# A change to a kernel

A Trainium2 kernel in Tile. Each change is traced through the code before it is run; then its result is given, and at the end why.

## The inputs

From the reference program:

~~~python
D_MODEL = 1024
BATCH = 1
SEQ = 512
DEPTH = 1
MIX_WIDTH = D_MODEL
ATTN_WIDTH = MIX_WIDTH // 2
SSM_WIDTH = MIX_WIDTH - ATTN_WIDTH
HEAD_DIM = 64
N_HEADS = ATTN_WIDTH // HEAD_DIM
DILATED_BRANCHES = ((128, 1), (512, 4), (2048, 16))
BLOCK = 128
SSM_GROUP = 16
N_SSM_GROUPS = SSM_WIDTH // SSM_GROUP
STATE_DIM = 64
D_FF = 2816
IN_WIDTH = 3 * ATTN_WIDTH + SSM_WIDTH
NORM_EPS = 1e-6
DT_MIN = 1e-3
DT_MAX = 1e-1
kernel_name = "hybrid_dilated_alibi_attn_s5_macaron_layer"
_drawn_inputs = setup_inputs
def setup_inputs(seed: int = 0) -> dict:
    key = jax.random.key(seed)
    ks = jax.random.split(key, 24)
    f32 = jnp.float32
    L = DEPTH
    def nrm(k, shape, scale):
        return jax.random.normal(k, shape, f32) * scale
    def gain(k):
        return 1.0 + 0.05 * jax.random.normal(k, (L, D_MODEL), f32)
    n_idx = jnp.arange(STATE_DIM, dtype=f32)
    a_re = -0.5 + 0.01 * jax.random.normal(ks[9], (L, N_SSM_GROUPS, STATE_DIM), f32)
    a_im = math.pi * n_idx + 0.01 * jax.random.normal(ks[10], (L, N_SSM_GROUPS, STATE_DIM), f32)
    log_dt = jax.random.uniform(ks[11], (L, N_SSM_GROUPS), f32,
                                math.log(DT_MIN), math.log(DT_MAX))
    return {
        "x": jax.random.normal(ks[0], (BATCH, SEQ, D_MODEL), f32),
        "ffn1_pre_g": gain(ks[1]),
        "ffn1_w_in": nrm(ks[2], (L, D_MODEL, 2 * D_FF), D_MODEL ** -0.5),
        "ffn1_w_out": nrm(ks[3], (L, D_FF, D_MODEL), D_FF ** -0.5),
        "ffn1_post_g": gain(ks[4]),
        "mix_pre_g": gain(ks[5]),
        "w_mix_in": nrm(ks[6], (L, D_MODEL, IN_WIDTH), D_MODEL ** -0.5),
        "a_re": a_re,
        "a_im": a_im,
        "log_dt": log_dt,
        "b_re": nrm(ks[12], (L, N_SSM_GROUPS, STATE_DIM, SSM_GROUP), (2 * SSM_GROUP) ** -0.5),
        "b_im": nrm(ks[13], (L, N_SSM_GROUPS, STATE_DIM, SSM_GROUP), (2 * SSM_GROUP) ** -0.5),
        "c_re": nrm(ks[14], (L, N_SSM_GROUPS, SSM_GROUP, STATE_DIM), (2 * STATE_DIM) ** -0.5),
        "c_im": nrm(ks[15], (L, N_SSM_GROUPS, SSM_GROUP, STATE_DIM), (2 * STATE_DIM) ** -0.5),
        "d_skip": nrm(ks[16], (L, SSM_WIDTH), 1.0),
        "w_glu": nrm(ks[17], (L, SSM_WIDTH, SSM_WIDTH), SSM_WIDTH ** -0.5),
        "b_glu": nrm(ks[18], (L, SSM_WIDTH), 0.01),
        "w_mix_out": nrm(ks[19], (L, MIX_WIDTH, D_MODEL), MIX_WIDTH ** -0.5),
        "mix_post_g": gain(ks[20]),
        "ffn2_pre_g": gain(ks[21]),
        "ffn2_w_in": nrm(ks[22], (L, D_MODEL, 2 * D_FF), D_MODEL ** -0.5),
        "ffn2_w_out": nrm(ks[23], (L, D_FF, D_MODEL), D_FF ** -0.5),
        "ffn2_post_g": gain(ks[7]),
    }
def setup_inputs(seed=0):
    import zlib
    import numpy as np
    out = dict(_drawn_inputs(seed))
    spreads = {}
    factors = {'a_re': 64.0,
     'b_re': 2.797,
     'b_im': 2.776,
     'c_re': 2.782,
     'c_im': 2.766,
     'b_glu': 23.458,
     'ffn2_post_g': 3.628}
    for name, (base, spread) in spreads.items():
        noise = np.random.default_rng([zlib.crc32(name.encode()), seed]).standard_normal(out[name].shape)
        drawn = base * np.exp(spread * noise) if base else spread * noise
        out[name] = __import__('jax').numpy.asarray(drawn.astype(out[name].dtype))
    for name, factor in factors.items():
        out[name] = (out[name] * factor).astype(out[name].dtype)
    return out
~~~

## The kernel

This version passes the check below. Parts that the changes do not touch are left out, as marked.

~~~python
import math
from contextlib import ExitStack
import concourse.bass as bass
import concourse.tile as tile
from concourse import mybir
from concourse.masks import make_identity
F32 = mybir.dt.float32
F32R = mybir.dt.float32r
I32 = mybir.dt.int32
AF = mybir.ActivationFunctionType
ALU = mybir.AluOpType
AX = mybir.AxisListType
PSUM = bass.MemoryType.PSUM
DRAM = bass.MemoryType.DRAM
P = 128
S = 512
D = 1024
KD = D // P
FF = 2816
NF = FF // P
FMAIN = ((0, 7), (7, 7), (14, 4))
NT = 4
FLAST = ((0, 6), (6, 6), (12, 6))
QOFF = (0, 128, 384, 768, 1280)
RING = 8
HT = S // 2
H = 8
E = 64
NP = 16
T = 4
NCH = S // T
SC = 8
SI = NCH // SC
EPS = 1e-6
BIG = 1e30
class Layer:
    def __init__(self, ctx, tc, a):
        self.tc, self.nc, self.a = tc, tc.nc, a
        pool = lambda n, b, **k: ctx.enter_context(tc.tile_pool(name=n, bufs=b, **k))
        self.cst = pool("cst", 1)
        self.big = pool("big", 6)
        self.wp = pool("wp", 2)
        self.tp = pool("tp", 4)
        self.sp = pool("sp", 2)
        self.ps = pool("ps", 8, space=PSUM)
        self.dr = pool("dr", 1, space=DRAM)
        nc = self.nc
        self.ident = self.cst.tile([P, P], F32, name="ident")
        make_identity(nc, self.ident)
        self.ones = self.cst.tile([P, 2], F32, name="ones")
        nc.vector.memset(self.ones, 1.0)
        self.mhalf = self.cst.tile([P, 4], F32, name="mhalf")
        nc.scalar.activation(out=self.mhalf, in_=self.ones[:, :1].to_broadcast([P, 4]), func=AF.Copy, scale=-0.5)
        self.sm = self.cst.tile([P, 52], F32, name="sm")
        self.gh = self.cst.tile([P, 52], F32, name="gh")
    def g(self, i, k, half=False):
        return (self.gh if half else self.sm)[:, 8 * i + k:8 * i + k + 1]
    def b16(self, name, dt=F32):
        return self.big.tile([P, KD, S], dt, name=name, tag="b16")
    def ktiles(self, name, dt=F32):
        t = self.b16(name, dt)
        f = lambda k: t[:, k]
        f.pair = lambda s: t[:, s]
        return f
    def bank(self, name):
        return self.ps.tile([P, S], F32, name=name, tag="bank")
    def tmp(self, name, dt=F32):
        return self.tp.tile([P, S], dt, name=name, tag="tmp")
    def wtiles(self, n, into=None):
        raw = self.wp.tile([P, 1024], F32, name="wraw", tag="wraw", bufs=3)
        if into is None:
            into = [self.wp.tile([P, 1024], F32R, name=t, tag=t, bufs=4) for t in ("whi", "wlo")]
        return [t[:, :n] for t in (raw, *into)]
    def wsplit(self, raw, hi, lo, pool=False, fix=lambda i: i):
        fix(self.nc.scalar.copy(out=hi, in_=raw))
        eng = self.nc.gpsimd if pool else self.nc.vector
        fix(eng.tensor_tensor(out=lo, in0=raw, in1=hi.bitcast(F32), op=ALU.subtract))
    def load(self, src, shape, into=None, pool=False):
        raw, hi, lo = self.wtiles(shape[0] * shape[1], into)
        self.nc.sync.dma_start(out=raw, in_=src)
        self.wsplit(raw, hi, lo, pool)
        v = lambda t: t.rearrange("p (k m) -> p k m", m=shape[1])
        return v(hi), v(lo)
    def tail_weights(self, pool):
        self.tw = [pool.tile([P, KD * NT * P], F32R, name="tw", tag=f"tw{i}", bufs=1) for i in range(2)]
    def load_tail(self, src, c, pool):
        sl = slice(c * 2 * NT * P, (c + 1) * 2 * NT * P)
        self.load(src[c], (2 * NT, P), [t[:, sl] for t in self.tw], pool)
    def fix(self, i):
        return self.tc.keep_in_program_order(i)
    def dma(self, **k):
        return self.fix(self.nc.sync.dma_start(**k))
    def mm(self, *a, fixed=True, **k):
        i = self.nc.tensor.matmul(*a, **k)
        if fixed:
            self.fix(i)
    def mm3(self, out, lh, ll, rh, rl, first, last, fixed=True):
        self.mm(out, lhsT=lh, rhs=rh, start=first, stop=False, fixed=fixed)
        self.mm(out, lhsT=lh, rhs=rl, start=False, stop=False, fixed=fixed)
        self.mm(out, lhsT=ll, rhs=rh, start=False, stop=last, fixed=fixed)
    def mmk(self, o, w, xh, xl, fixed=True, hooks={}):
        for k in range(KD):
            self.mm3(o, w[0][:, k], w[1][:, k], xh(k), xl(k), k == 0, k == KD - 1, fixed)
            if k in hooks:
                hooks[k]()
    def split(self, hi, lo, src, scale=None, fix=lambda i: i):
        nc = self.nc
        if scale is None:
            nc.scalar.copy(out=hi, in_=src)
            nc.vector.tensor_tensor(out=lo, in0=src, in1=hi.bitcast(F32), op=ALU.subtract)
        else:
            fix(nc.scalar.activation(out=hi, in_=src, func=AF.Copy, scale=scale))
            fix(nc.vector.scalar_tensor_tensor(out=lo, in0=src, scalar=scale, in1=hi.bitcast(F32),
                                               op0=ALU.mult, op1=ALU.subtract))
    def sq_acc(self, acc, src, first, eng=None, fix=lambda i: i):
        nc = self.nc
        t = acc
        if not first:
            t = self.tmp("sq")[:, :src.shape[-1]]
        fix(nc.scalar.activation(out=t, in_=src, func=AF.Square))
        if not first:
            i = (eng or nc.vector).tensor_tensor(out=acc, in0=acc, in1=t, op=ALU.add)
            if eng is nc.gpsimd:
                self.fix(i)
    def fold(self, acc, eng, fix):
        fix(eng.tensor_tensor(out=acc[:, :HT], in0=acc[:, :HT], in1=acc[:, HT:], op=ALU.add))
    def rstd(self, acc, y4, r, h0=0, h1=4, folded=False):
        nc = self.nc
        n = h1 - h0
        y = y4[:, h0:h1]
        def sums(more=(), fix=lambda i: i, fixp=None):
            st = self.bank("st")
            if folded and not more:
                self.fold(acc, nc.gpsimd, fixp or fix)
            t = [acc[:, 0 if folded else h0 * P:], *more]
            for i, ti in enumerate(t):
                for b in range(n):
                    self.mm(st[:, 2 * b:2 * b + 2], lhsT=ti[:, b * P:(b + 1) * P], rhs=self.ones,
                            start=i == 0 and b == 0, stop=i == len(t) - 1 and b == n - 1)
            v = self.sp.tile([P, 4], F32, name="nv", tag="nv")[:, :n]
            fix(nc.vector.tensor_scalar(out=v, in0=st[:, 0:2 * n:2], scalar1=1.0 / D, scalar2=EPS,
                                        op0=ALU.mult, op1=ALU.add))
            (fixp or fix)(nc.gpsimd.tensor_tensor(out=y, in0=v, in1=self.mhalf[:, :n], op=ALU.pow))
        def spread(fix=lambda i: i):
            rp = self.bank("rp")
            for b in range(n):
                self.mm(rp[:, b * P:(b + 1) * P], lhsT=y[:, b:b + 1].to_broadcast([P, P]),
                        rhs=self.ident, start=True, stop=True)
            if r is not None:
                fix(nc.scalar.copy(out=r[:, h0 * P:h1 * P], in_=rp[:, :n * P]))
            return rp[:, :n * P]
        return sums, spread
    def rtiles(self):
        return (self.cst.tile([P, 4], F32, name="r4", tag="r4", bufs=2),
                self.cst.tile([P, S], F32, name="rs", tag="rstd", bufs=2))
    def acct(self):
        return self.cst.tile([P, S], F32, name="acc", tag="acc", bufs=3)
# ... lines 158 to 206 left out
    def boundary(self, y, tail, ipost, half, inext, chunks):
# ... lines 208 to 213 left out
        n4, nr = self.rtiles()
        o = [self.bank("first") for _ in w]
        p4 = self.sp.tile([P, 4], F32, name="p4", tag="p4")
        bank, acc = [None], [self.acct(), self.acct()]
# ... lines 218 to 220 left out
        def product(h, m):
            if m % 2 == 0 or m == 7:
                bank[0] = self.bank("yt").rearrange("p (m t) -> p m t", m=2)
            b = bank[0][:, m % 2 if m < 6 else 0]
            for k in range(NT):
                th, tl = tail(k)
                self.mm3(b, tw[0][:, m, k], tw[1][:, m, k], th[:, hs[h]], tl[:, hs[h]], k == 0, k == NT - 1)
            return bank[0]
        def gather(h, m, n, b, fix=lambda i: i):
            ym = y.pair(slice(m, m + n))[:, :, hs[h]]
            fix(nc.vector.tensor_tensor(out=ym, in0=b[:, :n], in1=ym, op=ALU.add))
        def squares(h, m, n, eng, fix=lambda i: i):
            m2 = slice(m % 2, m % 2 + n)
            t = (acc[h] if m == 0 else self.tmp("sq")).rearrange("p (m t) -> p m t", m=2)[:, m2]
            fix(nc.scalar.activation(out=t, in_=y.pair(slice(m, m + n))[:, :, hs[h]], func=AF.Square))
            if m and eng:
                ac = acc[h].rearrange("p (m t) -> p m t", m=2)[:, m2]
                (fix if eng is V else fx)(eng.tensor_tensor(out=ac, in0=ac, in1=t, op=ALU.add))
            return t.rearrange("p m t -> p (m t)")
        def prep(h, k, fix=lambda i: i):
            t = y(k)[:, hs[h]]
            xk = self.x(k)[:, hs[h]]
            fix(nc.vector.scalar_tensor_tensor(out=t, in0=t, scalar=self.g(ipost, k, half), in1=rr[h],
                                               op0=ALU.mult, op1=ALU.mult))
            fix(nc.vector.tensor_tensor(out=xk, in0=t, in1=xk, op=ALU.add))
            self.split(xh(k)[:, hs[h]], xl(k)[:, hs[h]], xk, self.g(inext, k), fix)
            self.sq_acc(acc2[:, hs[h]], xk, k == 0, nc.gpsimd)
        def begin(h, k, only=None):
            for i in range(len(w)) if only is None else (only,):
                self.mm3(o[i][:, hs[h]], w[i][0][:, k], w[i][1][:, k], xh(k)[:, hs[h]], xl(k)[:, hs[h]],
                         k == 0, k == KD - 1)
        V, G, fx = nc.vector, nc.gpsimd, self.fix
# ... lines 253 to 296 left out
    def ffn_chunks(self, w_in):
        return [w_in[c] for c in (0, NF, 1, NF + 1)]
    def ffn(self, n, first, scope, params):
# ... lines 300 to 304 left out
        o0, _, r, late = first
# ... lines 306 to 311 left out
        step = lambda: next(hook, None)
# ... lines 313 to 317 left out
        def products(f):
            o[f] = []
            for i, c in enumerate((f, NF + f)):
                w = self.ahead.pop(0) if self.ahead else self.load(w_in[c], (KD, P), pool=i == 1)
                b = self.bank("gu")
                self.mmk(b, w, self.xh, self.xl, hooks=between.get((f, i), other[i]))
                o[f].append(b)
        def hidden(f):
            gt, ut = self.tmp("gt"), self.tmp("ut")
            nc.vector.tensor_tensor(out=gt, in0=o[f][0], in1=r, op=ALU.mult)
            nc.scalar.activation(out=gt, in_=gt, func=AF.Silu)
            nc.vector.tensor_tensor(out=ut, in0=o[f][1], in1=r, op=ALU.mult)
            nc.vector.tensor_tensor(out=ut, in0=ut, in1=gt, op=ALU.mult)
            self.split(ah(f % RING), al(f % RING), ut)
        def outp(i):
            f0, nf = FMAIN[i]
            for m in range(KD):
                wh, wl = self.load(w_out[m][:, f0:f0 + nf, :].rearrange("p k m -> p (k m)"), (nf, P), pool=m % 2 == 1)
                b = self.bank("yo")
                for k in range(nf):
                    s = (f0 + k) % RING
                    self.mm3(b, wh[:, k], wl[:, k], ah(s), al(s), k == 0, k == nf - 1)
                if i == 0:
                    nc.scalar.copy(out=y(m), in_=b)
                else:
                    nc.vector.tensor_tensor(out=y(m), in0=b, in1=y(m), op=ALU.add)
# ... lines 344 to 359 left out
        for f in range(NF):
# ... lines 361 to 376 left out
            if f == NF - NT:
# ... lines 378 to 380 left out
                self.tail_weights(scope.enter_context(self.tc.tile_pool(name="bd" + n, bufs=1)))
            if f >= NF - NT:
                self.load_tail(w_tail, f - (NF - NT), f % 2 == 1)
        tail = lambda k: (ah((NF - NT + k) % RING), al((NF - NT + k) % RING))
# ... lines 385 to 388 left out
    def tokens_first(self, scope):
        nc = self.nc
        pool = scope.enter_context(self.tc.tile_pool(name="fin", bufs=1))
        xt = self.ktiles("xt")
        self.xt = lambda b, d: xt(2 * b + d)
        self.gt = pool.tile([P, 2, S], F32, name="gt")
# ... lines 395 to 402 left out
    def finish(self, y, tail):
        nc, V, fx = self.nc, self.nc.vector, self.fix
        tw = [t.rearrange("p (k d c) -> p k d c", k=NT, d=2) for t in self.tw]
        sums = self.sp.tile([P, 4, 2], F32, name="sums", tag="sums")
        rs = self.sp.tile([P, 4], F32, name="rs", tag="rs")
        o, yg = {}, {}
        def product(b, d, k0=0, k1=NT):
            if k0 == 0:
                o[b, d] = self.bank("yt")
            ts = slice(b * P, (b + 1) * P)
            for k in range(k0, k1):
                th, tl = tail(k)
                self.mm3(o[b, d], th[:, ts], tl[:, ts], tw[0][:, k, d], tw[1][:, k, d], k == 0, k == NT - 1)
        def gather(b, d):
            fx(V.tensor_tensor(out=y(b, d), in0=o[b, d], in1=y(b, d), op=ALU.add))
            fx(nc.scalar.activation(out=self.tmp("sq"), in_=y(b, d), func=AF.Square, accum_out=sums[:, b, d:d + 1]))
        def gain(b, d):
            yg[b, d] = self.wp.tile([P, S], F32, name="yg", tag="whi", bufs=4)
            fx(V.tensor_tensor(out=yg[b, d], in0=y(b, d), in1=self.gt[:, d], op=ALU.mult))
        def half_sum(b):
            fx(V.tensor_scalar(out=sums[:, b, :1], in0=sums[:, b, :1], scalar1=4.0 / D, scalar2=4.0 * EPS,
                               op0=ALU.mult, op1=ALU.add))
        def scale(b):
            fx(V.scalar_tensor_tensor(out=sums[:, b, :1], in0=sums[:, b, 1:], scalar=4.0 / D, in1=sums[:, b, :1],
                                      op0=ALU.mult, op1=ALU.add))
            fx(nc.gpsimd.tensor_tensor(out=rs[:, b:b + 1], in0=sums[:, b, :1], in1=self.mhalf[:, :1], op=ALU.pow))
        def final(b, d):
            fx(V.scalar_tensor_tensor(out=yg[b, d], in0=yg[b, d], scalar=rs[:, b:b + 1], in1=self.xt(b, d),
                                      op0=ALU.mult, op1=ALU.add))
            fx((nc.scalar if d else nc.sync).dma_start(
                out=self.a["out"][b * P:(b + 1) * P, d * S:(d + 1) * S], in_=yg[b, d]))
# ... lines 434 to 453 left out
    def ssm_params(self, scope):
        nc, a = self.nc, self.a
        pool, pp = (scope.enter_context(self.tc.tile_pool(name=n, bufs=b)) for n, b in (("prb", 2), ("prm", 1)))
        cnt = [0]
        def new(shape=(NP,), dt=F32, tag=None, bufs=1):
            cnt[0] += 1
            n = tag or f"pp{cnt[0]}"
            return pp.tile([P] + list(shape), dt, name=f"pp{cnt[0]}", tag=n, bufs=bufs)
        V = nc.vector
        tt = lambda o, x, y, op: V.tensor_tensor(out=o, in0=x, in1=y, op=op)
        ts = lambda o, x, s1, s2, o0, o1: V.tensor_scalar(out=o, in0=x, scalar1=s1, scalar2=s2, op0=o0, op1=o1)
        stt = lambda o, x, s, y, o0, o1: V.scalar_tensor_tensor(out=o, in0=x, scalar=s, in1=y, op0=o0, op1=o1)
        MUL, ADD, SUB = ALU.mult, ALU.add, ALU.subtract
        MAGIC = 12582912.0
        ldt, ap, bt, ct = new(), new((2, NP)), new((2, NP, 16)), new((2, NP, 16))
# ... lines 469 to 475 left out
        self.dma(out=ct, in_=a["c_par"])
        def nearest(o, x, scale):
            ts(o, x, scale, MAGIC, MUL, ADD)
            V.tensor_scalar_add(o, o, -MAGIC)
# ... lines 480 to 533 left out
        tt(ab[1][1], e, sn, MUL)
        def cmul(o, x, y, neg_im=False, bc=None):
            shp = [P] + list(o[0].shape[1:])
            t1, t2 = new(shp[1:], tag=f"ct{len(shp)}", bufs=4), new(shp[1:], tag=f"ct{len(shp)}", bufs=4)
# ... lines 538 to 551 left out
        self.pw = self.cst.tile([P, 2, NP, SI], F32, name="pw")
        pw = lambda i: (self.pw[:, 0, :, i], self.pw[:, 1, :, i])
# ... lines 554 to 566 left out
        V.tensor_copy(out=m1[1], in_=ab[1][1])
        den, t0 = new(), new()
# ... lines 569 to 571 left out
        V.reciprocal(out=den, in_=den)
# ... lines 573 to 579 left out
        gb = [pool.tile([P, NP, T, 2, 16], F32, name="gb", tag="b8") for _ in range(2)]
        for q in range(2):
            nc.gpsimd.memset(gb[q], 0.0)
        G = None
        for j in range(T - 1, -1, -1):
            H = tuple(new((NP, 16), tag=f"G{q}", bufs=2) for q in range(2))
            cmul(H, G or (bt[:, 0], bt[:, 1]), ab[1] if G else f, bc=bc16)
            G = H
            yield
            for q in range(2):
                for g in range(2):
                    ps = slice(g * E, (g + 1) * E)
                    nc.scalar.copy(out=gb[q][ps, :, j, g, :], in_=G[q][ps])
            yield
        gbf = [t.rearrange("p n j g c -> p n (j g c)") for t in gb]
        self.w1d = self.dr.tile([P, 2, NP, P], F32, name="w1d")
        self.w2d = self.dr.tile([P, 2, NP, P], F32, name="w2d")
        self.kd = self.dr.tile([32, NP, T, 32], F32, name="kd")
        for q in range(2):
            for n4 in range(0, NP, 4):
                yield
                b = self.bank("w1t")
                for n in range(4):
                    nc.tensor.transpose(b[:, n * P:(n + 1) * P], gbf[q][:, n4 + n], self.ident)
                s = self.tmp("w1s")
                nc.scalar.copy(out=s, in_=b)
                nc.sync.dma_start(out=self.w1d[:, q, n4:n4 + 4].rearrange("p n m -> p (n m)"), in_=s)
        yield
        cz = [new((NP, 2, 16)) for _ in range(2)]
        for q in range(2):
            nc.gpsimd.memset(cz[q], 0.0)
            for g in range(2):
                ps = slice(g * E, (g + 1) * E)
                self.fix(nc.scalar.activation(out=cz[q][ps, :, g, :], in_=ct[ps, q], func=AF.Copy,
                                              scale=1.0 - 2.0 * q))
        czf = [t.rearrange("p n g c -> p n (g c)") for t in cz]
        kt = self.tmp("kt")
        yield
        kb = self.bank("kb")
        for n4 in range(4):
            o = kb[:, n4 * P:(n4 + 1) * P]
            for q in range(2):
                for n in range(4):
                    i = 4 * n4 + n
                    self.mm(o[n * 32:(n + 1) * 32], lhsT=czf[q][:, i], rhs=gbf[q][:, i], start=q == 0, stop=q == 1)
            if n4 == 1:
                yield
        nc.scalar.copy(out=kt, in_=kb)
        yield
        kc = self.bank("kc")
        for n4 in range(4):
            self.fix(nc.tensor.transpose(kc[:, n4 * P:(n4 + 1) * P], kt[:, n4 * P:(n4 + 1) * P], self.ident))
        kf = new((NP, 32))
        self.fix(tt(kf, self.ident[:, 96:P].unsqueeze(1).to_broadcast([P, NP, 32]),
                    dsk.unsqueeze(2).to_broadcast([P, NP, 32]), MUL))
        tt(kf, kc.rearrange("p (n c) -> p n c", c=32), kf, ADD)
        z = [pool.tile([P, NP, T, 2, 16], F32, name="zb", tag="b8") for _ in range(2)]
        for q in range(2):
            nc.gpsimd.memset(z[q], 0.0)
        for d in range(T):
            nc.sync.dma_start(out=self.kd[:, :, d], in_=kf[(T - 1 - d) * 32:(T - d) * 32])
        for t in range(T):
            yield
            w = (new((NP, 16), tag="w2r", bufs=2), new((NP, 16), tag="w2i", bufs=2))
            cmul(w, (ct[:, 0], ct[:, 1]), ab[t + 1], neg_im=True, bc=bc16)
            for q in range(2):
                for g in range(2):
                    ps = slice(g * E, (g + 1) * E)
                    nc.scalar.copy(out=z[q][ps, :, t, g, :], in_=w[q][ps])
        for q in range(2):
            nc.sync.dma_start(out=self.w2d[:, q], in_=z[q].rearrange("p n t g c -> p n (t g c)"))
    def attn_scores(self, ap, hp, qT, kT):
# ... lines 652 to 654 left out
        for _ in range(2):
            b = [self.bank("sc") for _ in range(3)]
            place.append([b[0][:, 384:], b[1][:, :256], b[0][:, :384], b[2]])
        for t in order:
            for i in range(2):
                rows = slice(i * E, i * E + E)
                self.mm(place[i][t], lhsT=qT[rows, t * P:(t + 1) * P], rhs=kT[rows, :(t + 1) * P], start=True, stop=True)
        out = []
        for i in range(2):
            bias = ap.tile([P, S], F32, name="bias", tag="bias", bufs=2)
            nc.sync.dma_start(out=bias, in_=self.a["bias"][2 * hp + i])
            sc = ap.tile([P, 1280], F32, name="sc", tag="sc", bufs=2)
            nm, den, rd = (ap.tile([P, 4], F32, name=n, tag=n, bufs=2) for n in ("nm", "den", "rd"))
            for t in order:
                so = sc[:, QOFF[t]:QOFF[t + 1]]
                nc.vector.tensor_tensor_reduce(out=so, in0=place[i][t], in1=bias[:, 384 - t * P:], scale=1.0,
                                               scalar=3e38, op0=ALU.add, op1=ALU.min, accum_out=nm[:, t:t + 1])
                nc.scalar.activation(out=so, in_=so, func=AF.Exp, bias=nm[:, t:t + 1], scale=-1.0,
                                     accum_out=den[:, t:t + 1])
            nc.vector.reciprocal(out=rd, in_=den)
            for t in range(4):
                so = sc[:, QOFF[t]:QOFF[t + 1]]
                if i == 0:
                    nc.scalar.activation(out=so, in_=so, func=AF.Copy, scale=rd[:, t:t + 1])
                else:
                    nc.vector.tensor_scalar_mul(so, so, rd[:, t:t + 1])
            out.append(sc)
        return out
    def attn_turn(self, ap, sc):
        nc = self.nc
        b = [self.bank("pt") for _ in range(3)]
        pt = ap.tile([P, 1280], F32, name="ptt", tag="ptt", bufs=2)
        place = (0, 512, 1024, 896)
        for kb in (0, 1, 3, 2):
            for t in range(kb, 4):
                i, o = divmod(place[kb] + (t - kb) * P, S)
                c = QOFF[t] + kb * P
                self.fix(nc.tensor.transpose(b[i][:, o:o + P], sc[:, c:c + P], self.ident))
        for i, n in enumerate((512, 512, 256)):
            nc.scalar.copy(out=pt[:, i * S:i * S + n], in_=b[i][:, :n])
        return [pt[:, place[kb]:place[kb] + (4 - kb) * P] for kb in range(4)]
    def attn_values(self, po, pt, vn):
        for kb in range(4):
            for i in range(2):
                self.mm(po[i * E:i * E + E, kb * P:], lhsT=vn[:, kb, i * E:i * E + E], rhs=pt[i][kb],
                        start=kb == 0, stop=kb == 3)
    def mix_chunks(self):
        return [self.a["wmi"][c] for c in range(12, 16)]
    def mix(self, first, scope):
        early = scope.enter_context(ExitStack())
        ap = early.enter_context(self.tc.tile_pool(name="att", bufs=2))
        nc, a, tc = self.nc, self.a, self.tc
        dr = self.dr
        xh, xl = self.xh, self.xl
        o0, r4, r, late = first
        ud = dr.tile([4, P, T, NCH], F32, name="ud")
        def proj(c, hooks={}, w=None):
            w = w or self.load(a["wmi"][c], (KD, P))
            o = self.bank("prj")
            for k in range(KD):
                self.mm3(o, w[0][:, k], w[1][:, k], xh(k), xl(k), k == 0, k == KD - 1)
                if k in hooks:
                    hooks[k]()
                if k == 3 and not hooks:
                    yield
            t = pr[c] = ap.tile([P, S], F32, name="qkvT"[c // 4] + "T", tag="qk", bufs=5)
            if c < 4:
                self.fix(nc.vector.scalar_tensor_tensor(out=t, in0=o, scalar=-0.125, in1=r, op0=ALU.mult, op1=ALU.mult))
            else:
                self.fix(nc.vector.tensor_tensor(out=t, in0=o, in1=r, op=ALU.mult))
            yield
        pr = {}
        um = self.b16("um").rearrange("p (a n) (b c) -> p a (n b) c", a=2, c=P)
        U, M = um[:, 0], um[:, 1]
        self.fix(nc.gpsimd.memset(M, 0.0))
        for j in range(T):
            nc.sync.dma_start(out=M[j * 32:(j + 1) * 32, :, j * 32:],
                              in_=self.kd[:, :, :T - j].rearrange("p n d c -> p n (d c)"))
        for _ in proj(0, {3: late[0], 7: late[1]}):
            pass
        w4 = self.load(a["wmi"][4], (KD, P))
        for m in range(4):
            ut = self.tmp("uT")
            dj = lambda v: v.rearrange("p (c j) -> p j c", j=T)
            nc.vector.tensor_tensor(out=ut.rearrange("p (j c) -> p j c", j=T), in0=dj(o0[m]), in1=dj(r), op=ALU.mult)
            nc.sync.dma_start(out=ud[m].rearrange("p j c -> p (j c)"), in_=ut)
        for j in range(T):
            nc.sync.dma_start(out=U[j * 32:(j + 1) * 32], in_=ud.rearrange("m (n c) j k -> j c (m n) k", c=32)[j])
        w1 = self.b16("w1").rearrange("p (a n) (b c) -> p a (n b) c", a=2, c=P)
        for c in range(2):
            nc.scalar.dma_start(out=w1[:, c], in_=self.w1d[:, c])
        for _ in proj(4, w=w4):
            pass
        def turn_v(hp):
            o = self.bank("vt")
            for b in range(4):
                self.fix(nc.tensor.transpose(o[:, b * P:(b + 1) * P], pr[8 + hp][:, b * P:(b + 1) * P], self.ident))
            vn[hp] = ap.tile([P, 4, P], F32, name="vn", tag="vn", bufs=2)
            nc.scalar.copy(out=vn[hp].rearrange("p b c -> p (b c)"), in_=o)
        Hs = self.b16("Hs").rearrange("p (q n) (b k) -> p q (n b) k", q=2, k=NCH)
        def states(n4):
            for c in range(2):
                b = self.bank("st")
                for n in range(4):
                    self.mm(b[:, n * NCH:(n + 1) * NCH], lhsT=w1[:, c, n4 + n], rhs=U[:, n4 + n], start=True, stop=True)
                nc.scalar.copy(out=Hs[:, c, n4:n4 + 4].rearrange("p n k -> p (n k)"), in_=b)
        def outputs(n4):
            w2 = self.wp.tile([P, 2, 4, P], F32, name="w2", tag="whi", bufs=4)
            nc.sync.dma_start(out=w2, in_=self.w2d[:, :, 4 * n4:4 * n4 + 4])
            b = self.bank("ys")
            for t in range(T):
                ct = slice(t * 32, (t + 1) * 32)
                for q in (None, 0, 1):
                    for n in range(4):
                        i = 4 * n4 + n
                        o = b[n * 32:(n + 1) * 32, t * NCH:(t + 1) * NCH]
                        if q is None:
                            self.mm(o, lhsT=M[:, i, ct], rhs=U[:, i], start=True, stop=False)
                        else:
                            self.mm(o[:, 1:], lhsT=w2[:, q, n, ct], rhs=Hs[:, q, i, :NCH - 1], start=False, stop=q == 1)
            t, z = self.tmp("ge"), zg[:, n4]
            nc.scalar.activation(out=t, in_=b, func=AF.Square)
            nc.vector.scalar_tensor_tensor(out=t, in0=t, scalar=1.0 / 0.044715, in1=b, op0=ALU.add, op1=ALU.mult)
            nc.scalar.activation(out=t, in_=t, func=AF.Tanh, scale=0.044715 * math.sqrt(2.0 / math.pi))
            nc.vector.scalar_tensor_tensor(out=z, in0=t, scalar=1.0, in1=b, op0=ALU.add, op1=ALU.mult)
            self.split(zt[:, n4], zt[:, 4 + n4], z)
        mo = {}
        def out_attn(m, ks=range(4)):
            if m not in mo:
                mo[m] = self.bank("mo"), self.load(a["wmoa"][m], (4, P))
            o, (wh, wl) = mo[m]
            for k in ks:
                self.mm3(o, wh[:, k], wl[:, k], cat[:, k], cat[:, 4 + k], k == 0, k == 3)
            if 3 in ks:
                nc.scalar.copy(out=y(m), in_=o)
        def pieces():
            for c in (1, 5, 8, 2, 6, 9, 3, 7, 10, 11):
                yield from proj(c)
        fill = pieces()
        f = lambda n=1: [next(fill, None) for _ in range(n)]
        vn = {}
        scores = lambda hp: self.attn_scores(ap, hp, pr[hp], pr[4 + hp])
        turn = lambda sc: self.attn_turn(ap, sc)
        def values(hp, pt):
            po = self.bank("pv")
            self.attn_values(po, pt, vn[hp])
            self.split(cat[:, hp], cat[:, 4 + hp], po)
        f()
        sc = scores(0)
        f(3)
        pt = [turn(sc[0])]
        f()
        pt.append(turn(sc[1]))
        sc = scores(1)
        f()
        states(0)
        states(4)
        turn_v(0)
        states(8)
        states(12)
        cat = self.b16("cat", F32R)
        scan = self.scan(ap, Hs)
        def go(n=1):
            for _ in range(n):
                next(scan, None)
        def fg(n=1):
            for _ in range(n):
                f()
                go()
        values(0, pt)
        go(2)
        pt = [turn(sc[0])]
        fg()
        pt.append(turn(sc[1]))
        fg(4)
        for hp in (2, 3):
            sc = scores(hp)
            fg(2)
            turn_v(hp - 1)
            fg()
            values(hp - 1, pt)
            if hp == 2:
                go()
                pt = [turn(sc[0])]
                fg()
                pt.append(turn(sc[1]))
                fg(2)
        go(SC)
        pt = [turn(sc[0]), turn(sc[1])]
        y = self.ktiles("ymix")
        out_attn(0, range(3))
        go(2)
        turn_v(3)
        out_attn(1, range(3))
        go(2)
        values(3, pt)
        out_attn(2, range(3))
        go(100)
        early.close()
        bdm = scope.enter_context(self.tc.tile_pool(name="bdm", bufs=1))
        self.tail_weights(bdm)
        zg = bdm.tile([P, 4, S], F32, name="zg")
        zt = self.b16("zz", F32R)
        tail = lambda c: self.load_tail(a["wmot"], c, True)
        for m in range(3):
            out_attn(m, (3,))
        tail(0)
        for m in range(3, 6):
            out_attn(m)
        tail(1)
        for n4 in range(4):
            outputs(n4)
        st = self.b16("so", F32R)
        so = [st[:, :4], st[:, 4:]]
        def glu(m2):
            wh, wl = self.load(a["wgl"][m2], (8, P), pool=m2 == 0)
            for mm in range(2):
                m = 2 * m2 + mm
                o = self.bank("gl")
                for k in range(4):
                    self.mm3(o, wh[:, 4 * mm + k], wl[:, 4 * mm + k], zt[:, k], zt[:, 4 + k], k == 0, k == 3)
                t = self.tmp("gt")
                nc.scalar.activation(out=t, in_=o, func=AF.Tanh, scale=0.25, bias=self.gh[:, 48 + m:49 + m])
                t2 = self.tmp("go")
                v = lambda w: w.rearrange("p (j c) -> p c j", j=T)
                nc.vector.scalar_tensor_tensor(out=t2.rearrange("p (c j) -> p c j", j=T), in0=v(t), scalar=1.0,
                                               in1=v(zg[:, m]), op0=ALU.add, op1=ALU.mult)
                self.split(so[0][:, m], so[1][:, m], t2, 0.25)
        out_attn(6)
        tail(2)
        glu(0)
        glu(1)
        tail(3)
        out_attn(7)
        return y, lambda i: (so[0][:, i], so[1][:, i])
    def scan(self, ap, Hs):
        tt = lambda o, x, y, op: self.fix(self.nc.vector.tensor_tensor(out=o, in0=x, in1=y, op=op))
        MUL, ADD, SUB = ALU.mult, ALU.add, ALU.subtract
        nb = 4
        h = Hs.rearrange("p q n (s i) -> p q n s i", i=SI)
        pw = self.pw
        def tmp(shape):
            t = ap.tile([P, nb * (SC - 1) * SI], F32, name="sx", tag="scan", bufs=4)
            n = math.prod(shape)
            names = " ".join("abcd"[:len(shape)])
            return t[:, :n].rearrange(f"p ({names}) -> p {names}", **dict(zip("abcd", shape)))
        def step(dst, src, pr, pi, shape):
            full = [2] + shape
            both = lambda v: v.unsqueeze(1).to_broadcast([P] + full)
            t1, t2 = tmp(full), tmp(full)
            tt(t1, both(pr), src, MUL)
            tt(t2, both(pi), src, MUL)
            tt(dst, dst, t1, ADD)
            tt(dst[:, 0], dst[:, 0], t2[:, 1], SUB)
            tt(dst[:, 1], dst[:, 1], t2[:, 0], ADD)
        b1 = lambda v: v.unsqueeze(2).to_broadcast([P, NP, SC])
        for i in range(1, SI):
            step(h[:, :, :, :, i], h[:, :, :, :, i - 1], b1(pw[:, 0, :, 0]), b1(pw[:, 1, :, 0]), [NP, SC])
            yield
        c = ap.tile([P, 2, NP, SC], F32, name="car", tag="car", bufs=1)
        self.fix(self.nc.vector.tensor_copy(out=c, in_=h[:, :, :, :, SI - 1]))
        yield
        for s in range(1, SC):
            step(c[:, :, :, s], c[:, :, :, s - 1], pw[:, 0, :, SI - 1], pw[:, 1, :, SI - 1], [NP])
            yield
        for n in range(0, NP, nb):
            bp = lambda v: v[:, n:n + nb].unsqueeze(2).to_broadcast([P, nb, SC - 1, SI])
            bs = lambda q: c[:, q, n:n + nb, :SC - 1].unsqueeze(3).to_broadcast([P, nb, SC - 1, SI])
            d = h[:, :, n:n + nb, 1:, :]
            for q in range(2):
                t1, t2 = tmp([nb, SC - 1, SI]), tmp([nb, SC - 1, SI])
                tt(t1, bp(pw[:, 0]), bs(q), MUL)
                tt(t2, bp(pw[:, 1]), bs(1 - q), MUL)
                tt(d[:, q], d[:, q], t1, ADD)
                tt(d[:, q], d[:, q], t2, SUB if q == 0 else ADD)
                yield
    def run(self, parts="fmg"):
        a = self.a
        nxt = {"f": (0, self.ffn_chunks(a["w1i"])), "m": (2, self.mix_chunks()), "g": (4, self.ffn_chunks(a["w2i"]))}
        post = {"f": (1, True), "m": (3, False)}
        ipre, chunks = nxt[parts[0]]
        first = self.start(chunks, ipre)
        for p, q in zip(parts, parts[1:] + " "):
            with ExitStack() as scope:
                if p == "m":
                    out = self.mix(first, scope)
                else:
                    out = self.ffn("w1" if p == "f" else "w2", first, scope, p == "f")
                if p != "g":
                    first = self.boundary(*out, *post[p], *nxt[q])
_SHAPES_OUT = (S, D)
def pack(i):
    import numpy as np
    c = np.ascontiguousarray
    mt = lambda w: c(w.reshape(w.shape[0] // P, P, w.shape[1] // P, P).transpose(2, 1, 0, 3))
    gn = lambda v: v.reshape(-1, P).T
    def two(w):
        return c(w[:, :, :-NT]), c(w[:, :, -NT:].reshape(4, 2, P, NT, P).transpose(0, 2, 1, 3, 4)).reshape(4, P, -1)
# ... lines 953 to 955 left out
    o["smalls"] = c(np.concatenate([gn(i[n][0]) for n in (
        "ffn1_pre_g", "ffn1_post_g", "mix_pre_g", "mix_post_g", "ffn2_pre_g", "ffn2_post_g", "b_glu")], 1))
    for n, s in (("w1", "ffn1"), ("w2", "ffn2")):
        o[n + "i"] = mt(i[s + "_w_in"][0]).reshape(2 * NF, P, D)
        o[n + "o"], o[n + "t"] = two(mt(i[s + "_w_out"][0]))
# ... lines 961 to 966 left out
    o["wmi"] = mt(wm).reshape(16, P, D)
    wo, o["wmot"] = two(mt(i["w_mix_out"][0]))
    o["wmoa"] = wo.reshape(KD, P, 4 * P)
    o["wgl"] = c(mt(i["w_glu"][0]).reshape(2, 2, P, 4 * P).transpose(0, 2, 1, 3)).reshape(2, P, 8 * P)
    st = lambda v: v.reshape(NP, 2, E, *v.shape[2:]).swapaxes(0, 1)
    gp = lambda v: np.moveaxis(st(v), 2, 1).reshape(P, NP, *v.shape[2:])
    d = np.arange(P)[:, None] + 384 - np.arange(S)
    n = (d <= 128) + (d % 4 == 0).astype(int) + (d % 16 == 0)
    n = np.where(d >= 0, n, 0)
    nlog = np.where(n > 0, -np.log(np.maximum(n, 1)), BIG)
    o["bias"] = c(np.stack([2.0 ** -(h + 1) * d + nlog for h in range(H)]).astype(np.float32))
    o["log_dt"] = c(i["log_dt"][0].reshape(NP, 2).T)
    o["d_skip"] = c(i["d_skip"][0].reshape(NP, 32).T)
    pair = lambda x, y: c(np.stack([x, y], 1))
    o["a_par"] = pair(gp(i["a_re"][0]), gp(i["a_im"][0]))
# ... lines 982 to 985 left out
def kernel(**inputs):
    import numpy as np
    import concourse.bacc as bacc
    from concourse.bass_utils import run_bass_kernel_spmd
    nc = bacc.Bacc("TRN2", target_bir_lowering=False, num_devices=1)
    arrays = pack(inputs)
    aps = {n: nc.dram_tensor(n, v.shape, mybir.dt.from_np(v.dtype), kind="ExternalInput").ap()
           for n, v in arrays.items()}
    aps["out"] = nc.dram_tensor("out", _SHAPES_OUT, F32, kind="ExternalOutput").ap()
# ... lines 995 to 1000 left out
~~~

## The check

Each version is built for the chip and then run in the instruction-level simulator with its race detector on. The run must end, and the outputs must be finite and agree with the reference within bounds. A version can fail by a data race, a semaphore race, a deadlock, NaN or inf, wrong values, a read of memory that it has not written, or a refusal by the build. The simulator fills memory that was never written with NaN and refuses most reads of bytes that still belong to an earlier tile. Tile gives a tile its slot at its first write; tiles of one tag take their slots in the order in which the code first writes them, while other ready work may be reordered; a deadlock over slots is found when the kernel is built.

## Change 1, to the kernel above

~~~diff
--- before.py
+++ after.py
@@ -51,6 +51,8 @@
         nc.vector.memset(self.ones, 1.0)
         self.mhalf = self.cst.tile([P, 4], F32, name="mhalf")
         nc.scalar.activation(out=self.mhalf, in_=self.ones[:, :1].to_broadcast([P, 4]), func=AF.Copy, scale=-0.5)
+        self.mone = self.cst.tile([P, 4], F32, name="mone")
+        nc.vector.memset(self.mone, -1.0)
         self.sm = self.cst.tile([P, 52], F32, name="sm")
         self.gh = self.cst.tile([P, 52], F32, name="gh")
     def g(self, i, k, half=False):
@@ -671,13 +673,16 @@
                                                scalar=3e38, op0=ALU.add, op1=ALU.min, accum_out=nm[:, t:t + 1])
                 nc.scalar.activation(out=so, in_=so, func=AF.Exp, bias=nm[:, t:t + 1], scale=-1.0,
                                      accum_out=den[:, t:t + 1])
-            nc.vector.reciprocal(out=rd, in_=den)
+            if hp < 2:
+                nc.vector.reciprocal(out=rd, in_=den)
+            else:
+                nc.gpsimd.tensor_tensor(out=rd, in0=den, in1=self.mone, op=ALU.pow)
             for t in range(4):
                 so = sc[:, QOFF[t]:QOFF[t + 1]]
-                if i == 0:
+                if hp < 2:
+                    nc.vector.tensor_scalar_mul(so, so, rd[:, t:t + 1])
+                else:
                     nc.scalar.activation(out=so, in_=so, func=AF.Copy, scale=rd[:, t:t + 1])
-                else:
-                    nc.vector.tensor_scalar_mul(so, so, rd[:, t:t + 1])
             out.append(sc)
         return out
     def attn_turn(self, ap, sc):
@@ -735,8 +740,9 @@
         w4 = self.load(a["wmi"][4], (KD, P))
         for m in range(4):
             ut = self.tmp("uT")
-            dj = lambda v: v.rearrange("p (c j) -> p j c", j=T)
-            nc.vector.tensor_tensor(out=ut.rearrange("p (j c) -> p j c", j=T), in0=dj(o0[m]), in1=dj(r), op=ALU.mult)
+            nc.vector.tensor_tensor(out=ut.rearrange("p (j i s) -> p s i j", j=T, s=SC),
+                                    in0=o0[m].rearrange("p (s i j) -> p s i j", j=T, s=SC),
+                                    in1=r.rearrange("p (s i j) -> p s i j", j=T, s=SC), op=ALU.mult)
             nc.sync.dma_start(out=ud[m].rearrange("p j c -> p (j c)"), in_=ut)
         for j in range(T):
             nc.sync.dma_start(out=U[j * 32:(j + 1) * 32], in_=ud.rearrange("m (n c) j k -> j c (m n) k", c=32)[j])
@@ -752,14 +758,17 @@
             vn[hp] = ap.tile([P, 4, P], F32, name="vn", tag="vn", bufs=2)
             nc.scalar.copy(out=vn[hp].rearrange("p b c -> p (b c)"), in_=o)
         Hs = self.b16("Hs").rearrange("p (q n) (b k) -> p q (n b) k", q=2, k=NCH)
+        ends = ap.tile([P, 2, NP, SC], F32, name="ends", tag="ends", bufs=1)
         def states(n4):
             for c in range(2):
                 b = self.bank("st")
                 for n in range(4):
                     self.mm(b[:, n * NCH:(n + 1) * NCH], lhsT=w1[:, c, n4 + n], rhs=U[:, n4 + n], start=True, stop=True)
-                nc.scalar.copy(out=Hs[:, c, n4:n4 + 4].rearrange("p n k -> p (n k)"), in_=b)
+                b = b.rearrange("p (n k) -> p n k", k=NCH)
+                nc.scalar.copy(out=Hs[:, c, n4:n4 + 4, SC:], in_=b[:, :, :NCH - SC])
+                nc.scalar.copy(out=ends[:, c, n4:n4 + 4], in_=b[:, :, NCH - SC:])
         def outputs(n4):
-            w2 = self.wp.tile([P, 2, 4, P], F32, name="w2", tag="whi", bufs=4)
+            w2 = self.wp.tile([P, 2, 4, P], F32, name="w2", tag="wraw", bufs=3)
             nc.sync.dma_start(out=w2, in_=self.w2d[:, :, 4 * n4:4 * n4 + 4])
             b = self.bank("ys")
             for t in range(T):
@@ -771,13 +780,14 @@
                         if q is None:
                             self.mm(o, lhsT=M[:, i, ct], rhs=U[:, i], start=True, stop=False)
                         else:
-                            self.mm(o[:, 1:], lhsT=w2[:, q, n, ct], rhs=Hs[:, q, i, :NCH - 1], start=False, stop=q == 1)
+                            self.mm(o, lhsT=w2[:, q, n, ct], rhs=Hs[:, q, i], start=False, stop=q == 1)
             t, z = self.tmp("ge"), zg[:, n4]
             nc.scalar.activation(out=t, in_=b, func=AF.Square)
             nc.vector.scalar_tensor_tensor(out=t, in0=t, scalar=1.0 / 0.044715, in1=b, op0=ALU.add, op1=ALU.mult)
             nc.scalar.activation(out=t, in_=t, func=AF.Tanh, scale=0.044715 * math.sqrt(2.0 / math.pi))
             nc.vector.scalar_tensor_tensor(out=z, in0=t, scalar=1.0, in1=b, op0=ALU.add, op1=ALU.mult)
             self.split(zt[:, n4], zt[:, 4 + n4], z)
+            nc.scalar.mul(z, z, 0.25)
         mo = {}
         def out_attn(m, ks=range(4)):
             if m not in mo:
@@ -805,15 +815,15 @@
         pt = [turn(sc[0])]
         f()
         pt.append(turn(sc[1]))
+        f()
         sc = scores(1)
-        f()
         states(0)
         states(4)
         turn_v(0)
         states(8)
         states(12)
         cat = self.b16("cat", F32R)
-        scan = self.scan(ap, Hs)
+        scan = self.scan(ap, Hs, ends)
         def go(n=1):
             for _ in range(n):
                 next(scan, None)
@@ -826,10 +836,10 @@
         pt = [turn(sc[0])]
         fg()
         pt.append(turn(sc[1]))
-        fg(4)
+        fg(5)
         for hp in (2, 3):
             sc = scores(hp)
-            fg(2)
+            fg()
             turn_v(hp - 1)
             fg()
             values(hp - 1, pt)
@@ -838,63 +848,69 @@
                 pt = [turn(sc[0])]
                 fg()
                 pt.append(turn(sc[1]))
-                fg(2)
-        go(SC)
+                fg(3)
+        go(7)
         pt = [turn(sc[0]), turn(sc[1])]
         y = self.ktiles("ymix")
         out_attn(0, range(3))
-        go(2)
+        go()
         turn_v(3)
         out_attn(1, range(3))
-        go(2)
         values(3, pt)
+        go()
         out_attn(2, range(3))
-        go(100)
         early.close()
         bdm = scope.enter_context(self.tc.tile_pool(name="bdm", bufs=1))
         self.tail_weights(bdm)
         zg = bdm.tile([P, 4, S], F32, name="zg")
         zt = self.b16("zz", F32R)
-        tail = lambda c: self.load_tail(a["wmot"], c, True)
+        tail = lambda c: self.load_tail(a["wmot"], c, False)
         for m in range(3):
             out_attn(m, (3,))
-        tail(0)
-        for m in range(3, 6):
-            out_attn(m)
-        tail(1)
+        go()
+        out_attn(3)
         for n4 in range(4):
             outputs(n4)
+            if n4 < 3:
+                if n4 == 0:
+                    go()
+                out_attn(4 + n4)
+                tail(n4)
         st = self.b16("so", F32R)
         so = [st[:, :4], st[:, 4:]]
-        def glu(m2):
-            wh, wl = self.load(a["wgl"][m2], (8, P), pool=m2 == 0)
-            for mm in range(2):
-                m = 2 * m2 + mm
-                o = self.bank("gl")
-                for k in range(4):
-                    self.mm3(o, wh[:, 4 * mm + k], wl[:, 4 * mm + k], zt[:, k], zt[:, 4 + k], k == 0, k == 3)
+        wg = [[v[:, 4 * m:4 * m + 4] for v in w] for w in (self.load(a["wgl"][m2], (8, P)) for m2 in range(2))
+              for m in range(2)]
+        og = {}
+        def glu(m, ks=range(4)):
+            if m not in og:
+                og[m] = self.bank("gl")
+            for k in ks:
+                self.mm3(og[m], wg[m][0][:, k], wg[m][1][:, k], zt[:, k], zt[:, 4 + k], k == 0, k == 3)
+            if 3 in ks:
                 t = self.tmp("gt")
-                nc.scalar.activation(out=t, in_=o, func=AF.Tanh, scale=0.25, bias=self.gh[:, 48 + m:49 + m])
+                nc.scalar.activation(out=t, in_=og[m], func=AF.Tanh, scale=0.25, bias=self.gh[:, 48 + m:49 + m])
                 t2 = self.tmp("go")
-                v = lambda w: w.rearrange("p (j c) -> p c j", j=T)
-                nc.vector.scalar_tensor_tensor(out=t2.rearrange("p (c j) -> p c j", j=T), in0=v(t), scalar=1.0,
-                                               in1=v(zg[:, m]), op0=ALU.add, op1=ALU.mult)
-                self.split(so[0][:, m], so[1][:, m], t2, 0.25)
-        out_attn(6)
-        tail(2)
-        glu(0)
-        glu(1)
+                nc.vector.scalar_tensor_tensor(out=t2, in0=t, scalar=1.0, in1=zg[:, m], op0=ALU.add, op1=ALU.mult)
+                v = lambda w: w.rearrange("p (s i j) -> p j i s", j=T, s=SC)
+                self.split(v(so[0][:, m]), v(so[1][:, m]), t2.rearrange("p (j i s) -> p j i s", j=T, s=SC))
+        for m in range(2):
+            glu(m, range(3))
+        for m in range(2):
+            glu(m, (3,))
+        glu(2)
         tail(3)
+        glu(3)
         out_attn(7)
         return y, lambda i: (so[0][:, i], so[1][:, i])
-    def scan(self, ap, Hs):
-        tt = lambda o, x, y, op: self.fix(self.nc.vector.tensor_tensor(out=o, in0=x, in1=y, op=op))
+    def scan(self, ap, Hs, ends):
+        V = self.nc.vector
+        tt = lambda o, x, y, op: self.fix(V.tensor_tensor(out=o, in0=x, in1=y, op=op))
         MUL, ADD, SUB = ALU.mult, ALU.add, ALU.subtract
         nb = 4
-        h = Hs.rearrange("p q n (s i) -> p q n s i", i=SI)
+        h = Hs.rearrange("p q n (i s) -> p q n i s", s=SC)
         pw = self.pw
         def tmp(shape):
-            t = ap.tile([P, nb * (SC - 1) * SI], F32, name="sx", tag="scan", bufs=4)
+            t = ap.tile([P, nb * (SI - 1) * SC], F32, name="sx", tag="scan", bufs=3)
             n = math.prod(shape)
             names = " ".join("abcd"[:len(shape)])
             return t[:, :n].rearrange(f"p ({names}) -> p {names}", **dict(zip("abcd", shape)))
@@ -909,25 +925,29 @@
             tt(dst[:, 1], dst[:, 1], t2[:, 0], ADD)
         b1 = lambda v: v.unsqueeze(2).to_broadcast([P, NP, SC])
         for i in range(1, SI):
-            step(h[:, :, :, :, i], h[:, :, :, :, i - 1], b1(pw[:, 0, :, 0]), b1(pw[:, 1, :, 0]), [NP, SC])
+            step(ends if i == SI - 1 else h[:, :, :, i + 1], h[:, :, :, i], b1(pw[:, 0, :, 0]), b1(pw[:, 1, :, 0]),
+                 [NP, SC])
             yield
-        c = ap.tile([P, 2, NP, SC], F32, name="car", tag="car", bufs=1)
-        self.fix(self.nc.vector.tensor_copy(out=c, in_=h[:, :, :, :, SI - 1]))
+        self.fix(V.memset(h[:, :, :, 0, :1], 0.0))
+        self.fix(V.tensor_copy(out=h[:, :, :, 0, 1:], in_=ends[:, :, :, :SC - 1]))
         yield
-        for s in range(1, SC):
-            step(c[:, :, :, s], c[:, :, :, s - 1], pw[:, 0, :, SI - 1], pw[:, 1, :, SI - 1], [NP])
+        for s in range(2, SC):
+            step(h[:, :, :, 0, s], h[:, :, :, 0, s - 1], pw[:, 0, :, SI - 1], pw[:, 1, :, SI - 1], [NP])
             yield
         for n in range(0, NP, nb):
-            bp = lambda v: v[:, n:n + nb].unsqueeze(2).to_broadcast([P, nb, SC - 1, SI])
-            bs = lambda q: c[:, q, n:n + nb, :SC - 1].unsqueeze(3).to_broadcast([P, nb, SC - 1, SI])
-            d = h[:, :, n:n + nb, 1:, :]
+            nn = slice(n, n + nb)
+            shape = [nb, SI - 1, SC]
+            c = h[:, :, nn, 0]
+            bp = lambda q: pw[:, q, nn, :SI - 1].unsqueeze(3).to_broadcast([P] + shape)
+            bc = lambda q: c[:, q].unsqueeze(2).to_broadcast([P] + shape)
+            d = h[:, :, nn, 1:]
             for q in range(2):
-                t1, t2 = tmp([nb, SC - 1, SI]), tmp([nb, SC - 1, SI])
-                tt(t1, bp(pw[:, 0]), bs(q), MUL)
-                tt(t2, bp(pw[:, 1]), bs(1 - q), MUL)
+                t1, t2 = tmp(shape), tmp(shape)
+                tt(t1, bp(0), bc(q), MUL)
+                tt(t2, bp(1), bc(1 - q), MUL)
                 tt(d[:, q], d[:, q], t1, ADD)
                 tt(d[:, q], d[:, q], t2, SUB if q == 0 else ADD)
-                yield
+            yield
     def run(self, parts="fmg"):
         a = self.a
         nxt = {"f": (0, self.ffn_chunks(a["w1i"])), "m": (2, self.mix_chunks()), "g": (4, self.ffn_chunks(a["w2i"]))}
~~~

### Trace

1. Hunks in order.
 - `mone`: new [P,4] F32 tile in `cst`, memset to -1.
 - `attn_scores`: `rd` comes from a GpSimd `pow` for `hp >= 2`; the scaling moves between VectorE and ScalarE.
 - `ut`: columns change from (j c) to (j i s).
 - `states`: `Hs` is written shifted by SC=8 columns; the last 8 columns go to the new tile `ends`.
 - `outputs`: `w2` moves from tag `whi` to `wraw`; the `Hs` matmul spans the full 128 columns; `z` is scaled by 0.25 after its split.
 - Schedule: `f`, `fg` and `go` counts change, and two `go()` calls fall after `early.close()`.
 - Tail and GLU: loads on VectorE, `wg` preloaded, `glu` per m, `so` written through a permuted view.
 - `scan`: new layout, no `car` tile, `scan` bufs 4 to 3.

2. `mone` is memset in the constructor, before any `attn_scores`. `pow(out=rd, in0=den, in1=self.mone)` has three [P,4] SBUF operands; no PSUM is touched, which GpSimd would not be allowed. `den` holds sums of exponentials whose largest term is 1, so it is positive. `rd[:, t:t + 1]` then serves as ScalarE's per-partition scale, a form the old code used for i=0. All four columns are written before use, and Tile orders the engines.

3. Column permutation. Here NCH=128, SC=8, SI=16. Token = s*64 + i*4 + j. `ut` as "p (j i s) -> p s i j" has strides s:1, i:8, j:128, and both inputs are viewed as (s i j) to the same [P,8,16,4] shape. So chunk s*16+i lands in column i*8+s of each j block. `ud` and `U` keep their shapes. `M` and `w1` act per column, so the permutation passes through.

4. State shift. `b[:, :, :NCH - SC]` is [P,4,120] into `Hs[..., SC:]`, also 120. Local input of chunk i goes to slot i+1, for i=0..14; i=15 goes to `ends`. Slot 0 is unwritten at this stage. Is it read before a write? The scan's first trip is dst `h[...,2]`, src `h[...,1]`, so it does not touch slot 0. Middle trip i=8: dst 9, src 8. Trip i=14: dst 15, src 14. Trip i=15: dst `ends`, src 15. Index 16 is never formed. Then `V.memset(h[:, :, :, 0, :1], 0.0)` and a copy of `ends` s=0..6 into slot 0, s=1..7, fill all eight columns before the carry loop reads them.

5. Carry values. The s loop starts at 2: `h[0,s] += pw[15]*h[0,s-1]`. Entry state of section 1 is `ends[0]` alone, because section 0 enters with zero, so starting at 2 is right. The last trip, s=7, uses `ends[6]`; `ends[7]` is not needed. The final pass adds `pw[:, q, nn, :15]` times slot 0 to slots 1..15: slot i' gets power index i'-1, which is i' chunks, matching the old use where chunk i got `pw` index i. The signs, SUB for q=0 and ADD for q=1, are retained. Shapes: [P,4,15,1] and [P,4,1,8] both broadcast to [P,4,15,8], equal to `d[:, q]`. `c` and `d` are disjoint slots, so q=0 does not disturb q=1.

6. Scratch. `tmp` is 4*15*8=480 floats; the largest step needs 2*16*8=256 and the final pass exactly 480. With three slots, t1 and t2 of one step are consumed by that step's adds before the next step's second tile needs a slot, so the code order never runs dry. In the att pool, scratch plus `car` or `ends` drops from 4*1792+1024 to 3*1920+1024 bytes per partition. `cst` gains only a small tile; the total cannot be formed.

7. Does any scan work run after `early.close()`, on a closed pool? Segments: 15 (i) + 1 (memset and copy) + 6 (s=2..7) + 4 (n) = 26. Calls: `go(2)`=2, `fg()`=3, `fg(5)`=8; hp=2: 9, 10, `go()` 11, `fg()` 12, `fg(3)` 15; hp=3: 16, 17; `go(7)`=24; `go()` 25; `go()` 26. Then the pool closes. The two later `go()` calls are the 27th and 28th and meet a finished generator through `next(scan, None)`. The suspicion closes exactly, with no segment to spare.

8. Projection supply: two segments each for chunks 1,5,8,2,6,9,3,7,10,11. `scores(1)` comes after f=6 (needs 1 and 5, done at 4); `turn_v(0)` needs 8, done at 6. `scores(2)` comes after 12 (needs 6, at 10). `turn_v(1)` comes after 13 (needs 9, at 12). `scores(3)` comes after 18 (needs 7, at 16); `turn_v(2)` after 19 (needs 10, at 18). `turn_v(3)` comes after 20 (needs 11). The `qk` tag has five slots: `pr[2]` reuses `pr[0]` after `scores(0)`, `pr[9]` and `pr[3]` come after `scores(1)`, `pr[7]` after `turn_v(0)`, and `pr[10]` and `pr[11]` after `scores(2)`. Every releasing reader is earlier in code.

9. Banks. `scores` takes six of eight; the f counts at its calls are now even, so no half projection holds a bank there. In hp=2 the next half projection and `turn_v(1)` make eight, and the readers that free the `sc` banks precede `values(1)` in code.

10. Weight tags. `w2` is 2*4*128=1024 floats, F32, exactly `wraw`'s shape. Its PE readers precede the next loads that need the slot. `whi`: three held by `out_attn(0..2)`, freed by the (3,) calls; later `wg` holds two and `out_attn(7)` one, of four. `b16`: at zz the live set is x, um, Hs, cat, ymix, zz, six in all; `so` is first written in `glu(0, ...)` or later, after `outputs(3)` has coded the last reads of um and Hs. No cycle appears in code order.

11. `outputs`. The start matmul covers 32 partitions by 128 columns in quadrant n; the two `Hs` products then accumulate on all 128 columns. The Trainium skill's PSUM page says a first matmul clears bits, not data, over bank and quadrant; each t's group ends before the next t starts, so earlier columns stay valid. Slot 0 supplies entry states, including zero for s=0, so dropping the `[1:]` offset agrees with the shift.

12. GLU scale and order. `zt` is split from the unscaled z, so the gate's `scale=0.25` still fits; the multiply by 0.25 on `z` follows both split reads, a tracked write-after-read. Then `t2` already carries the 0.25, and the split has no scale. `t2` in (j i s) goes into `so` seen as "p (s i j) -> p j i s", natural token order, with equal [P,4,16,8] shapes. The `bitcast` keeps the element size. `wg` is m2-major, so `wg[m]` matches the old 2*m2+mm. All of `out_attn` 0..7 and `tail` 0..3 are still called once complete.

13. Weighing: no step found a fault. The riskiest new access is slot 0 of `Hs`, which the states no longer write; `self.fix(V.memset(h[:, :, :, 0, :1], 0.0))` and the copy beside it close it. Next is the scan count, which ends at 26 just before `early.close()`. Unprinted lines of `boundary` and total space remain as small risks. The forecast is that the version should meet the check.

Verdict before the run: it passes the check (chance of passing: 88 in 100).

### Result

The version passed the check.

## Why change 1 passed

A near version was refused by the build:

~~~text
ValueError: Not enough space for pool "att" with 46.6875 kb per partition, max_allocated=0 in MemoryType.SB. There was 46.5 kb per partition left
  Pool allocated at kernel.py:710
  line 1016, in kernel: with ExitStack() as ctx:
~~~

From that version to this one:

~~~diff
--- before.py
+++ after.py
@@ -769,5 +769,5 @@
                 nc.scalar.copy(out=ends[:, c, n4:n4 + 4], in_=b[:, :, NCH - SC:])
         def outputs(n4):
-            w2 = bdm.tile([P, 2, 4, P], F32, name="w2", tag="w2", bufs=2)
+            w2 = self.wp.tile([P, 2, 4, P], F32, name="w2", tag="wraw", bufs=3)
             nc.sync.dma_start(out=w2, in_=self.w2d[:, :, 4 * n4:4 * n4 + 4])
             b = self.bank("ys")
@@ -911,5 +911,5 @@
         pw = self.pw
         def tmp(shape):
-            t = ap.tile([P, 2 * nb * (SI - 1) * SC], F32, name="sx", tag="scan", bufs=2)
+            t = ap.tile([P, nb * (SI - 1) * SC], F32, name="sx", tag="scan", bufs=3)
             n = math.prod(shape)
             names = " ".join("abcd"[:len(shape)])
~~~

SBUF space for pool `att` is where this most easily breaks. By printed tiles, in bytes per partition: `qk` 5*2048, `bias` 2*2048, `sc` 2*5120, `ptt` 2*5120, `vn` 2*2048, `ends` 1024, and `nm`, `den`, `rd` 2 each, 192 when each slot counts 32. That is 40128 without scratch.

The near version's `scan` tag, `2 * nb * (SI - 1) * SC` floats with `bufs=2`, adds 2*3840, giving 47808. This is exactly the refused 46.6875 kb, against 46.5 kb (47616) left, so 192 bytes too many.

Here `nb * (SI - 1) * SC` with `bufs=3` adds 3*1920, giving 45888, which leaves 1728 bytes under that limit. Dropping `car` offsets the 1024 of `ends`. The smaller tile still suffices: the final pass needs 4*15*8=480 floats, exactly its size.

The rule is in the message: a pool must fit the space left when it is allocated.

The near version's `bdm` would hold 32768 for `tw`, 8192 for `zg` and 8192 for `w2`, 48 KiB. That likely overflows as well, but was not run. Placing `w2` under `wraw` keeps `bdm` at 40 KiB.

The trace in hindsight. The forecast was right. Step 6 bears on what the near version broke: scratch plus carry falls from 8192 bytes (4*1792+1024) to 6784 (3*1920+1024), and 480 floats cover the final pass. Step 10 confirms that `w2` has the shape of `wraw`. Step 7's 26 segments recount correctly. One clause is false: in step 9 the f counts are even at `scores(1)` (6), `scores(2)` (12) and `scores(3)` (18), but `scores(0)` comes after a single `f()`, so chunk 1's half projection does hold a bank there; with the six of `scores` that makes seven of eight, so no harm follows. Step 6's "the total cannot be formed" concerned `cst`; the total of `att` can be formed from printed lines, though the space left appears only in the message. The pass settles step 13's doubt about "total space" and its doubt about unprinted lines of `boundary`, for this build and simulator run; no chip run is shown.

To carry over. When a change resizes scratch tiles or moves a tile between pools, add up each touched pool as slot bytes times `bufs` over all its tags, and compare it with the previous total before trusting that it fits.
